# A change to a kernel

A Trainium2 kernel in Tile. Each change is traced through the code before it is run; then its result is given, and at the end why.

## The inputs

From the reference program:

~~~python
D_MODEL = 1024
BATCH = 1
SEQ = 512
DEPTH = 2
N_MIXERS = 3
PLE_DIM = 256
NORM_EPS = 1e-6
D_FF = ((8 * D_MODEL + 3 * 256 - 1) // (3 * 256)) * 256
SSD_D_INNER = 2 * D_MODEL
SSD_HEADDIM = 64
SSD_HEADS = SSD_D_INNER // SSD_HEADDIM
SSD_GROUPS = 8
SSD_STATE = 128
SSD_CONV = 5
SSD_CHUNK = 128
SSD_CONV_DIM = SSD_D_INNER + 2 * SSD_GROUPS * SSD_STATE
SSD_IN_DIM = SSD_D_INNER + SSD_CONV_DIM + 2 * SSD_HEADS
HY_WIDTH = D_MODEL
HY_SHORT = 3
HY_EMB_DIM = 33
HY_BANDS = (HY_EMB_DIM - 1) // 2
HY_FILTER_HIDDEN = 64
HY_DECAY_TARGET = 1e-2
HY_FAST_DECAY_PCT = 0.3
HY_SLOW_DECAY_PCT = 1.5
GLA_HEADS = 4
GLA_KEY_DIM = D_MODEL // 2
GLA_VALUE_DIM = D_MODEL
GLA_HEAD_K = GLA_KEY_DIM // GLA_HEADS
GLA_HEAD_V = GLA_VALUE_DIM // GLA_HEADS
GLA_GATE_RANK = 16
GLA_GATE_NORMALIZER = 16.0
GLA_CHUNK = 64
GLA_IN_DIM = 2 * GLA_KEY_DIM + 2 * GLA_VALUE_DIM + 2 * GLA_GATE_RANK
kernel_name = 'bidir_hybrid_ssd_hyena_gla_block'
~~~

The reference program's inputs, by name, type and shape:

~~~text
x: float32 [1, 512, 1024]
p: float32 [2, 1, 512, 256]
norm_mix: float32 [2, 1024]
norm_ffn: float32 [2, 1024]
norm_ple: float32 [2, 1024]
ple_gate: float32 [2, 1024, 1024]
ple_proj: float32 [2, 256, 1024]
ffn_w1: float32 [2, 1024, 2816]
ffn_w3: float32 [2, 1024, 2816]
ffn_w2: float32 [2, 2816, 1024]
final_norm: float32 [1024]
ssd_in_w: float32 [1, 1024, 6208]
ssd_conv_w: float32 [1, 5, 4096]
ssd_conv_b: float32 [1, 4096]
ssd_dt_bias: float32 [1, 2, 32]
ssd_a_log: float32 [1, 2, 32]
ssd_d: float32 [1, 32]
ssd_norm: float32 [1, 2048]
ssd_out_w: float32 [1, 2048, 1024]
hy_in_w: float32 [1, 1024, 3072]
hy_in_b: float32 [1, 3072]
hy_conv_w: float32 [1, 3, 3072]
hy_conv_b: float32 [1, 3072]
hy_f_w1: float32 [1, 33, 64]
hy_f_b1: float32 [1, 64]
hy_f_w2: float32 [1, 64, 64]
hy_f_b2: float32 [1, 64]
hy_f_w3: float32 [1, 64, 2048]
hy_sin_freq: float32 [1, 64]
hy_skip: float32 [1, 1024]
hy_out_w: float32 [1, 1024, 1024]
hy_out_b: float32 [1, 1024]
gla_in_w: float32 [0, 1024, 3104]
gla_gk_w: float32 [0, 2, 16, 512]
gla_gk_b: float32 [0, 2, 512]
gla_norm: float32 [0, 256]
gla_out_w: float32 [0, 1024, 1024]
~~~

## The kernel

This version passes the check below. Parts that the changes do not touch are left out, as marked.

~~~python
import math
from contextlib import ExitStack
import numpy as np
import concourse.bass as bass
import concourse.tile as tile
from concourse import mybir
from concourse.masks import make_identity
F32 = mybir.dt.float32
F32R = mybir.dt.float32r
AF = mybir.ActivationFunctionType
ALU = mybir.AluOpType
P = 128
T = 512
D = 1024
KD = D // P
NF = 22
EPS = 1e-6
NH = 32
NG = 8
NC = 4
TPB = 8
FF_PARTS = ((0, 7), (7, 14), (14, 22))
BIG = -1.0e30
DBG = None
def order_mk(name, ms, ks, hold=0):
    ms, ks = list(ms), list(ks)
    out = []
    for m in ms[:hold]:
        out += [(name, k, m) for k in ks[:-1]]
    out += [(name, ks[-1], m) for m in ms[:hold]]
    for m in ms[hold:]:
        out += [(name, k, m) for k in ks]
    return out
def order_ssd_in(g):
    o = []
    for m in (32 + g, 40 + g, 16 + 2 * g, 17 + 2 * g):
        o += [("ssd_in", k, m) for k in range(KD)]
    for k in range(KD):
        o += [("ssd_in", k, 2 * g), ("ssd_in", k, 2 * g + 1)]
    return o
def order_ffn_up(i, j):
    return [(f"w1_{i}", k, j) for k in range(KD)] + [(f"w3_{i}", k, j) for k in range(KD)]
def order_ffn_down(i, part):
    a, b = FF_PARTS[part]
    return order_mk(f"w2_{i}", range(KD), range(a, b), hold=2 if part == 2 else 0)
def hy_cols(c):
    return (16 + c, 8 + c, c)
SSD_SEQ = [("in", 0), ("in", 1), ("mix", 0)]
for _g in range(2, NG):
    SSD_SEQ += [("in", _g), ("mix", _g - 1)]
SSD_SEQ += [("mix", NG - 1), ("outa", 0), ("outb", 0)]
def ffn_seq():
    seq = []
    for part, (a, b) in enumerate(FF_PARTS):
        last = part == len(FF_PARTS) - 1
        first = a + (1 if part else 0)
        for j in range(first, b + (0 if last else 1)):
            seq.append(("up", j))
        seq.append(("down", part))
    return seq
def weight_order():
    o = order_mk("proj_0", range(KD), range(2))
    for kind, g in SSD_SEQ:
        if kind == "in":
            o += order_ssd_in(g)
        elif kind == "outa":
            o += order_mk("ssd_out", range(KD), range(0, 8))
        elif kind == "outb":
            o += order_mk("ssd_out", range(KD), range(8, 16), hold=2)
    for i in range(2):
        for kind, j in ffn_seq():
            o += order_ffn_up(i, j) if kind == "up" else order_ffn_down(i, j)
        o += order_mk(f"gate_{i}", range(KD), range(KD))
        if i == 0:
            o += order_mk("proj_1", range(KD), range(2))
            for c in range(KD):
                for m in hy_cols(c):
                    o += [("hy_in", k, m) for k in range(KD)]
            o += order_mk("hy_out", range(KD), range(0, 4))
            o += order_mk("hy_out", range(KD), range(4, 8), hold=2)
    return o
PAR = {}
# ... lines 83 to 91 left out
NPAR = _n
def pack_inputs(a):
# ... lines 94 to 103 left out
    W = np.zeros((nb, P, TPB, P), f)
# ... lines 105 to 108 left out
    par = np.zeros((P, NPAR), f)
    def col(name, v):
        o, w = PAR[name]
        par[:, o:o + w] = v
    def chunks(v):
        return v.reshape(-1, P).T
# ... lines 115 to 155 left out
    cs = np.stack([np.cos(np.outer(n, fr)), np.sin(np.outer(n, fr))])
# ... lines 157 to 164 left out
def body(ctx, tc, d, outT):
    nc = tc.nc
    V, A, G, PE = nc.vector, nc.scalar, nc.gpsimd, nc.tensor
    const = ctx.enter_context(tc.tile_pool(name="const", bufs=1))
    hpool = ctx.enter_context(tc.tile_pool(name="hpool", bufs=1))
    apool = ctx.enter_context(tc.tile_pool(name="apool", bufs=32))
    wpool = ctx.enter_context(tc.tile_pool(name="wpool", bufs=3))
    npool = ctx.enter_context(tc.tile_pool(name="npool", bufs=1))
    dram = ctx.enter_context(tc.tile_pool(name="dram", bufs=1, space=bass.MemoryType.DRAM))
    psum = ctx.enter_context(tc.tile_pool(name="psum", bufs=4, space=bass.MemoryType.PSUM))
    def dbg(name, ap):
        if DBG is not None and name in DBG:
            nc.sync.dma_start(DBG[name], ap)
    def mm_ps():
        return psum.tile([P, T], F32, tag="mm", name="mm_ps")
    def aux_ps():
        return psum.tile([P, T], F32, tag="aux", name="aux_ps")
    def act_tile(dt=F32R):
        return apool.tile([P, T], dt, tag="act", name="act")
    h = [hpool.tile([P, T], F32, tag=f"h{k}", name=f"h{k}") for k in range(KD)]
    par = const.tile([P, NPAR], F32, tag="par", name="par")
    nc.scalar.dma_start(par, d["par"])
    ident = const.tile([P, P], F32, tag="ident", name="ident")
    make_identity(nc, ident)
    ones = const.tile([P, P], F32, tag="ones", name="ones")
    V.memset(ones, 1.0)
    eps_t = const.tile([P, 1], F32, tag="eps", name="eps_t")
    V.memset(eps_t, EPS)
    def pc(name, i, n=1):
        o, _ = PAR[name]
        return par[:, o + i:o + i + n]
    order = weight_order()
    nblk = (len(order) + TPB - 1) // TPB
    blocks = {}
    pos = [0]
    split_mode = ["ssd"]
    def emit_block(b):
        raw = wpool.tile([P, TPB, P], F32, tag="raw", name="w_raw", bufs=3)
        nc.sync.dma_start(raw, d["W"][b])
        hi = wpool.tile([P, TPB, P], F32R, tag="hi", name="w_hi")
        lo = wpool.tile([P, TPB, P], F32R, tag="lo", name="w_lo")
        if split_mode[0] == "ssd":
            A.copy(hi, raw)
            (V if b % 2 else G).tensor_sub(lo, raw, hi.bitcast(F32))
        else:
            A.copy(hi, raw)
            V.tensor_sub(lo, raw, hi.bitcast(F32))
        blocks[b] = (hi, lo)
    def weight(key, n=1):
        t = pos[0]
        assert order[t] == key, (order[t], key)
        pos[0] += n
        b = t // TPB
        if b not in blocks:
            emit_block(b)
        hi, lo = blocks[b]
        i = t % TPB
        return hi[:, i:i + n, :].rearrange("p a b -> p (a b)"), lo[:, i:i + n, :].rearrange("p a b -> p (a b)")
    def mm3(ps, w, x, start, stop):
        (whi, wlo), (xhi, xlo) = w, x
        PE.matmul(ps, whi, xhi, start=start, stop=False)
        PE.matmul(ps, whi, xlo, start=False, stop=False)
        PE.matmul(ps, wlo, xhi, start=False, stop=stop)
    def dense(keys, rhs, evac):
        last = {}
        for n, k, m in keys:
            last[m] = k
        acc = {}
        for key in keys:
            _, k, m = key
            first = m not in acc
            if first:
                acc[m] = mm_ps()
            w = weight(key)
            mm3(acc[m], w, rhs[k], first, last[m] == k)
            if last[m] == k:
                evac(m, acc.pop(m))
    def split(src, hi=None, lo=None, scale=None):
        hi = hi if hi is not None else act_tile()
        lo = lo if lo is not None else act_tile()
        if scale is None:
            A.copy(hi, src)
            V.tensor_sub(lo, src, hi.bitcast(F32))
        else:
            A.activation(hi, src, AF.Copy, scale=scale)
            V.scalar_tensor_tensor(lo, src, scale, hi.bitcast(F32), ALU.mult, ALU.subtract)
        return hi, lo
    class Norm:
        def __init__(self, wname):
            self.wname, self.n, self.rhs = wname, 0, {}
        def add(self, k, prep=True):
            if self.n == 0:
                self.S = npool.tile([P, T], F32, tag="S", name="S")
                A.activation(self.S, h[k], AF.Square)
            else:
                sq = npool.tile([P, T], F32, tag="sq", name="sq")
                A.activation(sq, h[k], AF.Square)
                V.tensor_add(self.S, self.S, sq)
            self.n += 1
            if prep:
                self.rhs[k] = split(h[k], scale=pc(self.wname, k))
            if self.n == KD:
                self.finish()
        def finish(self):
            ps = aux_ps()
            for c in range(NC):
                PE.matmul(ps[:, c:c + 1], self.S[:, c * P:c * P + P], ones[:, 0:1], start=True, stop=True)
            self.rt = npool.tile([P, NC], F32, tag="rt", name="rt", bufs=2)
            A.activation(self.rt, ps[:, 0:NC], AF.Sqrt, scale=1.0 / D, bias=eps_t)
            V.reciprocal(self.rt, self.rt)
            dg = npool.tile([P, T], F32, tag="sq", name="dg")
            for c in range(NC):
                V.tensor_scalar_mul(dg[:, c * P:c * P + P], ident, self.rt[:, c:c + 1])
            ps = aux_ps()
            PE.matmul(ps, ones, dg, start=True, stop=True)
            self.R = npool.tile([P, T], F32, tag="R", name="R")
            A.copy(self.R, ps)
        def full(self):
            for k in range(KD):
                t = npool.tile([P, T], F32, tag="sq", name="hn")
                V.scalar_tensor_tensor(t, h[k], pc(self.wname, k), self.R, ALU.mult, ALU.mult)
                self.rhs[k] = split(t)
    Hd = dram.tile([4, P, 4, 2, 256], F32, tag="Hd", name="Hd")
    pjd = dram.tile([2, KD, P, T], F32, tag="pjd", name="pjd")
    FRd = dram.tile([2, NH, T], F32, tag="FRd", name="FRd")
    def load_split(pool, src, tag):
        hi = pool.tile([P, 2048], F32R, tag=tag + "h", name=tag + "h", bufs=1)
        lo = pool.tile([P, 2048], F32R, tag=tag + "l", name=tag + "l", bufs=1)
        for i in range(2):
            s = slice(i * TPB * P, (i + 1) * TPB * P)
            raw = wpool.tile([P, TPB * P], F32, tag="raw", name="craw", bufs=3)
            nc.scalar.dma_start(raw, src[:, s])
            A.copy(hi[:, s], raw)
            V.tensor_sub(lo[:, s], raw, hi[:, s].bitcast(F32))
        return hi, lo
    def forward(CF, mv):
        out = {}
        ch, cl = (c.rearrange("p (par cs blk f) -> p par cs blk f", par=2, cs=2, blk=2) for c in CF)
        for cs in range(2):
            for q in (1, 0):
                ps = aux_ps()
                for fch in range(2):
                    for blk in range(2):
                        fs = slice(fch * P, fch * P + P)
                        mm3(ps[:, fch * 256:fch * 256 + 256],
                            (ch[:, q, cs, blk, fs], cl[:, q, cs, blk, fs]), mv(cs, q, blk), blk == 0, blk == 1)
                out[cs, q] = ps
        return out
    def parity(pool, tag, bufs, pss, outs):
        for cs in range(2):
            o = pool.tile([P, T], F32, tag=tag, name="par_o", bufs=bufs)
            A.copy(o, pss[cs, 1])
            V.tensor_add(outs[2 * cs], pss[cs, 0], o)
            if cs == 0:
                V.tensor_sub(outs[1], pss[cs, 0], o)
            else:
                V.tensor_sub(outs[3], o, pss[cs, 0])
    def sine(k, src):
        magic = 12582912.0
        V.tensor_scalar(k, src, 1.0 / (2 * math.pi), magic, ALU.mult, ALU.add)
        V.tensor_scalar_add(k, k, -magic)
        c1 = 6.28125
        c2 = float(np.float32(np.floor((2 * math.pi - c1) * 2 ** 22) / 2 ** 22))
        c3 = 2 * math.pi - c1 - c2
        for c in (c1, c2, c3):
            V.scalar_tensor_tensor(src, k, -c, src, ALU.mult, ALU.add)
        lim = float(np.nextafter(np.float32(math.pi), np.float32(0)))
        V.tensor_scalar(src, src, lim, -lim, ALU.min, ALU.max)
        A.activation(src, src, AF.Sin)
    def hyena_filters(pool):
        m_ = lambda: pool.tile([P, T], F32, tag="m", name="m", bufs=2)
        zT = m_()[:33]
        nc.scalar.dma_start(zT, d["zT"])
        w1 = pool.tile([33, 64], F32, tag="w1", name="w1")
        nc.scalar.dma_start(w1, d["hw1"])
        w2 = pool.tile([64, P], F32, tag="w2", name="w2")
        nc.scalar.dma_start(w2, d["hw2"])
        hp = pool.tile([P, 3], F32, tag="hp", name="hp")
        nc.scalar.dma_start(hp, d["hp"])
        w3 = pool.tile([P, 2048], F32, tag="eo", name="w3")
        nc.scalar.dma_start(w3, d["hw3"])
        w3h = pool.tile([P, 2048], F32R, tag="w3h", name="w3h")
        w3l = pool.tile([64, 2048], F32R, tag="w3l", name="w3l")
        A.copy(w3h, w3)
        V.tensor_sub(w3l, w3[:64], w3h[:64].bitcast(F32))
        CF = load_split(pool, d["CF"], "CF")
        yield
        ps = aux_ps()
# ... lines 353 to 357 left out
        ps = aux_ps()
        PE.matmul(ps, w2, a1, start=True, stop=True)
# ... lines 360 to 362 left out
        hh = pool.tile([P, T], F32R, tag="hh", name="hh")
        A.copy(hh, a2)
        hl = pool.tile([P, T], F32R, tag="hl", name="hl")
# ... lines 366 to 368 left out
        for q in range(4):
            dec = pool.tile([P, 4, 256], F32, tag="dec", name="dec")
            nc.scalar.dma_start(dec, d["dec"][q])
            eo = pool.tile([P, 4, 2, 256], F32, tag="eo", name="eo")
            for b in range(4):
# ... lines 374 to 378 left out
                ft = pool.tile([P, 2, 256], F32, tag="ft", name="ft", bufs=2)
# ... lines 380 to 385 left out
            eh = pool.tile([P, 4, 2, 256], F32R, tag="eh", name="eh")
            el = pool.tile([P, 4, 2, 256], F32R, tag="el", name="el")
            A.copy(eh, eo)
            V.tensor_sub(el, eo, eh.bitcast(F32))
            yield
            pss = forward(CF, lambda cs, par_, blk: (eh[:, par_ * 2 + blk, cs], el[:, par_ * 2 + blk, cs]))
            Ht = pool.tile([P, 4, T], F32, tag="eo", name="Ht")
            parity(pool, "ft", 2, pss, [Ht[:, j] for j in range(4)])
            nc.scalar.dma_start(Hd[q].rearrange("p a b c -> p a (b c)"), Ht)
            yield
    def ple_proj(pool, i, tags):
        pr = {}
        for k in range(2):
            raw = pool.tile([P, T], F32, tag=tags[0], name="ppr", bufs=tags[3])
            nc.scalar.dma_start(raw, d["pT"][i, k])
            pp = pool.tile([P, 2, T], F32R, tag=tags[1][k], name="pp", bufs=tags[2])
            pr[k] = split(raw, pp[:, 0], pp[:, 1])
        def evac(m, ps):
            t = pool.tile([P, T], F32, tag=tags[0], name="ppo", bufs=tags[3])
            A.copy(t, ps)
            nc.scalar.dma_start(pjd[i, m], t)
        dense(order_mk(f"proj_{i}", range(KD), range(2)), pr, evac)
    def ssd(next_norm):
        pool = sctx.enter_context(tc.tile_pool(name="ssd", bufs=1))
        ple_proj(pool, 0, ("pre", ("FB", "FB"), 4, 2))
        nm = Norm("nmix0")
        for k in range(KD):
            nc.sync.dma_start(h[k], d["xT"][k])
        for k in range(KD):
            nm.add(k, prep=False)
        nm.full()
        wdt = pool.tile([P, KD, 64], F32, tag="y", name="wdt", bufs=3)
        nc.scalar.dma_start(wdt, d["wdt"])
        tri = pool.tile([P, 2, P], F32, tag="tri", name="tri")
        nc.scalar.dma_start(tri, d["tri"])
        for k in range(KD):
            G.tensor_scalar_mul(wdt[:, k], wdt[:, k], pc("nmix0", k))
        ps = aux_ps()
        for c in range(NC):
            for k in range(KD):
                PE.matmul(ps[:, c * 64:c * 64 + 64], h[k][:, c * P:c * P + P], wdt[:, k], start=k == 0, stop=k == KD - 1)
        rt = nm.rt
        def sm(name):
            return pool.tile([P, NC, 64], F32, tag=name, name=name)
        u = pool.tile([P, NC, 64], F32, tag="M", name="dtt", bufs=4)
        for c in range(NC):
            V.scalar_tensor_tensor(u[:, c], ps[:, c * 64:c * 64 + 64], rt[:, c:c + 1], pc("dtb", 0, 64), ALU.mult, ALU.add)
        na = pool.tile([P, NC, 64], F32, tag="M", name="dtt", bufs=4)
        V.scalar_tensor_tensor(na, u, -1.0, u, ALU.mult, ALU.min)
        e = pool.tile([P, NC, 64], F32, tag="M", name="dtt", bufs=4)
        A.activation(e, na, AF.Exp)
        V.tensor_scalar_add(na, e, 2.0)
        V.reciprocal(na, na)
# ... lines 439 to 442 left out
        q = pool.tile([P, NC, 64], F32, tag="M", name="dtt", bufs=4)
# ... lines 444 to 451 left out
        aa = pool.tile([P, 64], F32, tag="aa", name="aa")
# ... lines 453 to 455 left out
        for dr in range(2):
# ... lines 457 to 459 left out
            fr = pool.tile([32, T], F32, tag="pre", name="fr", bufs=2)
# ... lines 461 to 465 left out
        ps = aux_ps()
        pcol = ps[:, 0:256].rearrange("p (c x) -> p c x", c=NC)
        for dr in range(2):
# ... lines 469 to 472 left out
        bcol = sm("bcol")
# ... lines 474 to 478 left out
        wS = sm("wS")
        A.copy(wS, ptot)
        V.tensor_add(wS, wS, bcol)
        A.activation(wS, wS, AF.Exp)
        yT = {}
        def mix_in(g):
            t = {}
            for key, m in (("B", 32 + g), ("C", 40 + g), ("x0", 16 + 2 * g), ("x1", 17 + 2 * g)):
                c = m - 16
                ps = mm_ps()
                for k in range(KD):
                    mm3(ps, weight(("ssd_in", k, m)), nm.rhs[k], k == 0, k == KD - 1)
                pre = pool.tile([P, T], F32, tag="pre", name="pre", bufs=2)
                A.activation(pre, ps, AF.Identity, bias=pc("cb", c), scale=pc("cw", 5 * c + 2))
                for j in (0, 1, 3, 4):
                    o = j - 2
                    a, b = max(0, -o), T - max(0, o)
                    V.scalar_tensor_tensor(pre[:, a:b], ps[:, a + o:b + o], pc("cw", 5 * c + j), pre[:, a:b], ALU.mult, ALU.add)
                t[key] = pool.tile([P, T], F32, tag="s" + key, name="s" + key, bufs=2 if key == "C" else 1)
                A.activation(t[key], pre, AF.Silu)
            pz = [mm_ps(), mm_ps()]
            for k in range(KD):
                whi, wlo = weight(("ssd_in", k, 2 * g), 2)
                xhi, xlo = nm.rhs[k]
                for c in range(NC):
                    o = pz[c // 2][:, (c % 2) * 256:(c % 2) * 256 + 256]
                    cs = slice(c * P, c * P + P)
                    PE.matmul(o, xhi[:, cs], whi, start=k == 0 and c % 2 == 0, stop=False)
                    PE.matmul(o, xhi[:, cs], wlo, start=False, stop=False)
                    PE.matmul(o, xlo[:, cs], whi, start=False, stop=k == KD - 1 and c % 2 == 1)
            t["z"] = pool.tile([P, NC, 256], F32, tag="z", name="z", bufs=2)
            for i in range(2):
                A.activation(t["z"][:, 2 * i:2 * i + 2].rearrange("p c x -> p (c x)"), pz[i], AF.Silu)
            return t
        def mix(g, t, ssq, slot):
            Bc, Cc = t["B"], t["C"]
            ps = aux_ps().rearrange("p (c x) -> p c x", c=NC)
            for c in range(NC):
                PE.transpose(ps[:, c], Bc[:, c * P:c * P + P], ident)
            BT = npool.tile([P, NC, P], F32, tag="S", name="BT")
            A.copy(BT, ps)
            XT = pool.tile([P, NC, 256], F32, tag="XT", name="XT")
# ... lines 521 to 529 left out
            CB = npool.tile([P, NC, P], F32, tag="R", name="CB")
            A.copy(CB, ps)
            xw = pool.tile([P, 6, 256], F32, tag="xw", name="xw")
            for dr in range(2):
                V.tensor_mul(xw.rearrange("p (c a) (h x) -> p a c h x", a=2, h=4)[:, dr], X4[:, dr:dr + 3],
                             wS[:, dr:dr + 3, dr * 32 + 4 * g:dr * 32 + 4 * g + 4].unsqueeze(3).broadcast_to([P, 3, 4, 64]))
            pS = {}
            ST = pool.tile([P, 6, 256], F32, tag="ST", name="ST")
            def si(c, dr):
                return 2 * c - 1 + dr
            def eLh(c, dr):
                return eL[:, c, dr * 32 + 4 * g:dr * 32 + 4 * g + 4].unsqueeze(2).broadcast_to([P, 4, 64])
            def contribution(c):
                pS[c] = aux_ps().rearrange("p (a x) -> p a x", a=2)
                a, b = (0, 1) if c == 0 else (5, 6) if c == 3 else (2 * c - 1, 2 * c + 1)
                PE.matmul(pS[c][:, 0:b - a], BT[:, c], xw[:, a:b], start=True, stop=True)
            def carry(c, dr):
                n = c + 1 if dr == 0 else c - 1
                tmp = pool.tile([P, 256], F32, tag="stt", name="stt", bufs=2)
                G.tensor_mul(tmp.rearrange("p (h x) -> p h x", h=4), ST[:, si(c, dr)].rearrange("p (h x) -> p h x", h=4), eLh(c, dr))
                V.tensor_add(ST[:, si(n, dr)], tmp, pS[c][:, 1 - dr])
# ... lines 551 to 560 left out
            y = pool.tile([P, NC, 256], F32, tag="y", name="y", bufs=3)
            dsk = pc("dsk", 4 * g, 4).unsqueeze(1).unsqueeze(3).broadcast_to([P, NC, 4, 64])
            G.tensor_mul(y.rearrange("p c (h x) -> p c h x", h=4), X4, dsk)
            M = []
            for j in range(4):
                hd = 4 * g + j
                FB = pool.tile([P, 2, T], F32, tag="FB", name="FB", bufs=4)
                nc.sync.dma_start(FB, FRd[:, hd].partition_broadcast(P))
                for dr in range(2):
                    G.affine_select(FB[:, dr], FB[:, dr], pattern=[[0, NC], [1 - 2 * dr, P]], compare_op=ALU.is_ge,
                                    fill=BIG, base=0, channel_multiplier=2 * dr - 1)
                    for c in range(NC):
                        e = FB[:, dr, c * P:c * P + P]
                        A.activation(e, e, AF.Exp, bias=bcol[:, c, dr * 32 + hd:dr * 32 + hd + 1])
                m = pool.tile([P, T], F32, tag="M", name="M", bufs=4)
                V.tensor_add(m, FB[:, 0], FB[:, 1])
                V.tensor_mul(m, m, CB.rearrange("p c x -> p (c x)"))
                M.append(m)
            for cp in range(2):
                ps = aux_ps().rearrange("p (c x) -> p c x", c=2)
                for ci in range(2):
                    c = 2 * cp + ci
                    for j in range(4):
                        PE.matmul(ps[:, ci, j * 64:j * 64 + 64], M[j][:, c * P:c * P + P], XT[:, c, j * 64:j * 64 + 64],
                                  start=True, stop=True)
                V.tensor_add(y[:, 2 * cp:2 * cp + 2], y[:, 2 * cp:2 * cp + 2], ps)
            for c in range(NC):
                a, b = (1, 2) if c == 0 else (0, 1) if c == 3 else (0, 2)
                ps = aux_ps().rearrange("p (a x) -> p a x", a=2)
                PE.matmul(ps[:, a:b], Cc[:, c * P:c * P + P], ST[:, si(c, a):si(c, b)], start=True, stop=True)
                yo = npool.tile([P, 2, 4, 64], F32, tag="sq", name="yo")
                ef = eF[:, c].rearrange("p (a x) -> p a x", a=2)[:, a:b, 4 * g:4 * g + 4].unsqueeze(3).broadcast_to([P, b - a, 4, 64])
                V.tensor_mul(yo[:, a:b], ps.rearrange("p a (h x) -> p a h x", h=4)[:, a:b], ef)
                for i in range(a, b):
                    V.tensor_add(y[:, c], y[:, c], yo[:, i].rearrange("p h x -> p (h x)"))
            if g == 0:
                dbg("y0", y)
            V.tensor_mul(y, y, t["z"])
            for c in range(NC):
                junk = pool.tile([P, 256], F32, tag="stt", name="junk", bufs=2)
                A.activation(junk, y[:, c], AF.Square, accum_out=ssq[:, slot, c:c + 1])
            return y
        def finish(pair, ys, ssq):
            rs = pool.tile([P, 2, NC], F32, tag="rs", name="rs", bufs=2)
            A.activation(rs, ssq, AF.Sqrt, scale=1.0 / 256, bias=eps_t)
            V.reciprocal(rs, rs)
            for n, g in enumerate(pair):
                y = ys[g]
                for c in range(NC):
                    V.tensor_scalar_mul(y[:, c], y[:, c], rs[:, n, c:c + 1])
                for i in range(2):
                    ps = aux_ps()
                    for c in range(NC):
                        PE.transpose(ps[:, c * P:c * P + P], y[:, c, i * P:i * P + P], ident)
                    yT[2 * g + i] = split(ps, scale=pc("ssdn", 2 * g + i))
        def out_a():
            def evac(m, ps):
                V.tensor_add(h[m], h[m], ps)
            dense(order_mk("ssd_out", range(KD), range(0, 8)), yT, evac)
        def out_b():
            def evac(m, ps):
                V.tensor_add(h[m], h[m], ps)
                next_norm.add(m)
            dense(order_mk("ssd_out", range(KD), range(8, 16), hold=2), yT, evac)
        ts_, ys = {}, {}
        ssq = None
        for kind, g in SSD_SEQ:
            if kind == "in":
                ts_[g] = mix_in(g)
            elif kind == "mix":
                if g % 2 == 0:
                    ssq = pool.tile([P, 2, NC], F32, tag="ssq", name="ssq", bufs=2)
                ys[g] = mix(g, ts_.pop(g), ssq, g % 2)
                if g % 2 == 1:
                    finish((g - 1, g), ys, ssq)
            elif kind == "outa":
                out_a()
            else:
                out_b()
    def ffn(i, nm, next_norm, side=iter(())):
        with tc.tile_pool(name=f"ffn{i}", bufs=2) as pool:
            gs = {}
            for kind, j in ffn_seq():
                if kind == "up":
                    pa, pb = [], []
                    def evac(m, ps):
                        pa.append(ps)
                    dense([(f"w1_{i}", k, j) for k in range(KD)], nm.rhs, evac)
                    dense([(f"w3_{i}", k, j) for k in range(KD)], nm.rhs, evac)
                    a = pool.tile([P, T], F32, tag="fa", name="fa")
                    V.tensor_mul(a, pa[0], nm.R)
                    A.activation(a, a, AF.Silu)
                    b = pool.tile([P, T], F32, tag="fb", name="fb")
                    V.tensor_mul(b, pa[1], nm.R)
                    V.tensor_mul(b, b, a)
                    gs[j] = split(b)
                    next(side, None)
                else:
                    lastp = j == len(FF_PARTS) - 1
                    def evac(m, ps):
                        V.tensor_add(h[m], h[m], ps)
                        if lastp:
                            next_norm.add(m)
                    dense(order_ffn_down(i, j), gs, evac)
    def ple(i, nm, next_norm, prep):
        with tc.tile_pool(name=f"ple{i}", bufs=2) as pool:
            def evac(m, ps):
                pj = pool.tile([P, T], F32, tag="pj", name="pj", bufs=3)
                nc.scalar.dma_start(pj, pjd[i, m])
                a = pool.tile([P, T], F32, tag="pa", name="pa")
                V.tensor_mul(a, ps, nm.R)
                A.activation(a, a, AF.Sigmoid)
                V.tensor_mul(a, a, pj)
                V.tensor_add(h[m], h[m], a)
                next_norm.add(m, prep=prep)
            dense(order_mk(f"gate_{i}", range(KD), range(KD)), nm.rhs, evac)
    def hyena(nm, next_norm):
        pool = hctx.enter_context(tc.tile_pool(name="hy", bufs=1))
        ple_proj(pool, 1, ("tmp", ("uh", "ul"), 1, 5))
        nm.full()
        CF = load_split(pool, d["CF"], "CF")
        CI = load_split(pool, d["CI"], "CI")
        cih, cil = (c.rearrange("p (fch par cs t) -> p fch par cs t", fch=2, par=2, cs=2) for c in CI)
        w3_ = pc("hcw", 0, 72).rearrange("p (m j) -> p m j", j=3)
        cb = pool.tile([P, 24], F32, tag="cbx", name="cbx")
        e0 = pool.tile([P, 24], F32, tag="e0", name="e0")
        e2 = pool.tile([P, 24], F32, tag="e2", name="e2")
# ... lines 688 to 694 left out
        def conv(m, dst):
            ps = mm_ps()
            for k in range(KD):
                mm3(ps, weight(("hy_in", k, m)), nm.rhs[k], k == 0, k == KD - 1)
            A.activation(dst, ps, AF.Identity, bias=cb[:, m:m + 1], scale=pc("hcw", 3 * m + 1))
            V.scalar_tensor_tensor(dst[:, 1:T], ps[:, 0:T - 1], pc("hcw", 3 * m), dst[:, 1:T], ALU.mult, ALU.add)
            V.scalar_tensor_tensor(dst[:, 0:T - 1], ps[:, 1:T], pc("hcw", 3 * m + 2), dst[:, 0:T - 1], ALU.mult, ALU.add)
            V.tensor_sub(dst[:, 0:1], dst[:, 0:1], e0[:, m:m + 1])
            V.tensor_sub(dst[:, T - 1:T], dst[:, T - 1:T], e2[:, m:m + 1])
        def half(par_first):
            return par_first.rearrange("p (j a) -> p a j", a=2)
        def project(c):
            v = pool.tile([P, T], F32, tag="tmp", name="hv", bufs=5)
            conv(16 + c, v)
            x1 = pool.tile([P, T], F32, tag="tmp", name="hx1", bufs=5)
            conv(8 + c, x1)
            us[c] = act_tile(F32)
            V.tensor_mul(us[c].rearrange("p (a j) -> p a j", a=2), half(v), half(x1))
            x0s[c] = act_tile(F32)
            conv(c, x0s[c])
        def out(ks, hold, last):
            def evac(m, ps):
                if last:
                    V.scalar_tensor_tensor(h[m], ps, pc("hob", m), h[m], ALU.add, ALU.add)
                    next_norm.add(m)
                else:
                    V.tensor_add(h[m], h[m], ps)
            dense(order_mk("hy_out", range(KD), ks, hold=hold), yh, evac)
        def convolve(q):
            Ht = pool.tile([P, 4, T], F32, tag="Ht", name="Ht")
            nc.scalar.dma_start(Ht, Hd[q].rearrange("p a b c -> p a (b c)"))
            uh = pool.tile([P, 4, 256], F32R, tag="uh", name="uh")
            ul = pool.tile([P, 4, 256], F32R, tag="ul", name="ul")
            for ci in range(2):
                u = us[2 * q + ci]
                ps = aux_ps().rearrange("p (b x) -> p b x", b=4)
                for b in range(4):
                    PE.transpose(ps[:, b], u[:, b * P:b * P + P], ident)
                split(ps, uh[:, :, ci * P:ci * P + P], ul[:, :, ci * P:ci * P + P])
            pss = forward(CF, lambda cs, par_, blk: (uh[:, par_ * 2 + blk], ul[:, par_ * 2 + blk]))
            U = pool.tile([P, 4, T], F32, tag="U", name="U")
            parity(pool, "tmp", 5, pss, [U[:, j] for j in range(4)])
            for j in range(2):
                t1, t2 = (pool.tile([P, T], F32, tag="tmp", name="ht", bufs=5) for _ in range(2))
                a, b = U[:, j], U[:, 2 + j]
                G.tensor_mul(t1, b, Ht[:, 2 + j])
                V.tensor_mul(t2, b, Ht[:, j])
                V.tensor_mul(b, a, Ht[:, j])
                V.tensor_sub(b, b, t1)
                V.tensor_mul(a, a, Ht[:, 2 + j])
                V.tensor_add(a, a, t2)
            PQ = {}
            for par_ in range(2):
                for cs in range(2):
                    w = pool.tile([P, T], F32, tag="tmp", name="pq", bufs=5)
                    op = V.tensor_add if cs == par_ else V.tensor_sub
                    op(w, U[:, 2 - 2 * cs], U[:, 3 - 2 * cs])
                    hi = pool.tile([P, T], F32R, tag=f"ph{par_}{cs}", name="ph")
                    lo = pool.tile([P, T], F32R, tag=f"pl{par_}{cs}", name="pl")
                    PQ[par_, cs] = split(w, hi, lo)
            return PQ
        def back(q, PQ):
            for ci in range(2):
                c = 2 * q + ci
                ps = aux_ps()
                for par_ in range(2):
                    n = 0
                    for cs in range(2):
                        for fch in range(2):
                            fs = slice(fch * 256 + ci * P, fch * 256 + ci * P + P)
                            mm3(ps[:, par_ * 256:par_ * 256 + 256], (PQ[par_, cs][0][:, fs], PQ[par_, cs][1][:, fs]),
                                (cih[:, fch, par_, cs], cil[:, fch, par_, cs]), n == 0, n == 3)
                            n += 1
                t1 = pool.tile([P, T], F32, tag="tmp", name="hyv", bufs=5)
                V.scalar_tensor_tensor(t1, us[c], pc("hskip", c), ps, ALU.mult, ALU.add)
                y = pool.tile([P, T], F32, tag="tmp", name="hyy", bufs=5)
                V.tensor_mul(half(y), t1.rearrange("p (a j) -> p a j", a=2), half(x0s[c]))
                yh[c] = split(y)
        pq = {}
        for q in range(4):
            project(2 * q)
            project(2 * q + 1)
            if q > 1:
                back(q - 2, pq.pop(q - 2))
            if q:
                pq[q - 1] = convolve(q - 1)
        back(2, pq.pop(2))
        pq[3] = convolve(3)
        out(range(0, 4), 0, False)
        back(3, pq.pop(3))
# ... lines 785 to 789 left out
    with tc.tile_pool(name="hf", bufs=1) as fpool:
# ... lines 791 to 803 left out
def kernel(**inputs):
# ... lines 805 to 808 left out
    d = {n: nc.dram_tensor(n, v.shape, mybir.dt.from_np(v.dtype), kind="ExternalInput").ap() for n, v in arrays.items()}
    outT = nc.dram_tensor("outT", (KD, P, T), F32, kind="ExternalOutput").ap()
# ... lines 811 to 817 left out
~~~

## The check

Each version is built for the chip and then run in the instruction-level simulator with its race detector on. The run must end, and the outputs must be finite and agree with the reference within bounds. A version can fail by a data race, a semaphore race, a deadlock, NaN or inf, wrong values, a read of memory that it has not written, or a refusal by the build. The simulator fills memory that was never written with NaN and refuses most reads of bytes that still belong to an earlier tile. Tile gives a tile its slot at its first write; tiles of one tag take their slots in the order in which the code first writes them, while other ready work may be reordered; a deadlock over slots is found when the kernel is built.

## Change 1, to the kernel above

~~~diff
--- before.py
+++ after.py
@@ -45,10 +45,6 @@
     return order_mk(f"w2_{i}", range(KD), range(a, b), hold=2 if part == 2 else 0)
 def hy_cols(c):
     return (16 + c, 8 + c, c)
-SSD_SEQ = [("in", 0), ("in", 1), ("mix", 0)]
-for _g in range(2, NG):
-    SSD_SEQ += [("in", _g), ("mix", _g - 1)]
-SSD_SEQ += [("mix", NG - 1), ("outa", 0), ("outb", 0)]
 def ffn_seq():
     seq = []
     for part, (a, b) in enumerate(FF_PARTS):
@@ -60,13 +56,10 @@
     return seq
 def weight_order():
     o = order_mk("proj_0", range(KD), range(2))
-    for kind, g in SSD_SEQ:
-        if kind == "in":
-            o += order_ssd_in(g)
-        elif kind == "outa":
-            o += order_mk("ssd_out", range(KD), range(0, 8))
-        elif kind == "outb":
-            o += order_mk("ssd_out", range(KD), range(8, 16), hold=2)
+    for g in range(NG):
+        o += order_ssd_in(g)
+    o += order_mk("ssd_out", range(KD), range(0, 8))
+    o += order_mk("ssd_out", range(KD), range(8, 16), hold=2)
     for i in range(2):
         for kind, j in ffn_seq():
             o += order_ffn_up(i, j) if kind == "up" else order_ffn_down(i, j)
@@ -197,18 +190,16 @@
     nblk = (len(order) + TPB - 1) // TPB
     blocks = {}
     pos = [0]
-    split_mode = ["ssd"]
+    ssd_blocks = (2, 2 + 6 * NG)
+    def pool_lo(b):
+        return ssd_blocks[0] <= b < ssd_blocks[1] and b % 2 == 0
     def emit_block(b):
         raw = wpool.tile([P, TPB, P], F32, tag="raw", name="w_raw", bufs=3)
         nc.sync.dma_start(raw, d["W"][b])
         hi = wpool.tile([P, TPB, P], F32R, tag="hi", name="w_hi")
         lo = wpool.tile([P, TPB, P], F32R, tag="lo", name="w_lo")
-        if split_mode[0] == "ssd":
-            A.copy(hi, raw)
-            (V if b % 2 else G).tensor_sub(lo, raw, hi.bitcast(F32))
-        else:
-            A.copy(hi, raw)
-            V.tensor_sub(lo, raw, hi.bitcast(F32))
+        A.copy(hi, raw)
+        (G if pool_lo(b) else V).tensor_sub(lo, raw, hi.bitcast(F32))
         blocks[b] = (hi, lo)
     def weight(key, n=1):
         t = pos[0]
@@ -257,7 +248,7 @@
                 self.S = npool.tile([P, T], F32, tag="S", name="S")
                 A.activation(self.S, h[k], AF.Square)
             else:
-                sq = npool.tile([P, T], F32, tag="sq", name="sq")
+                sq = npool.tile([P, T], F32, tag="sq", name="sq", bufs=2)
                 A.activation(sq, h[k], AF.Square)
                 V.tensor_add(self.S, self.S, sq)
             self.n += 1
@@ -272,7 +263,7 @@
             self.rt = npool.tile([P, NC], F32, tag="rt", name="rt", bufs=2)
             A.activation(self.rt, ps[:, 0:NC], AF.Sqrt, scale=1.0 / D, bias=eps_t)
             V.reciprocal(self.rt, self.rt)
-            dg = npool.tile([P, T], F32, tag="sq", name="dg")
+            dg = npool.tile([P, T], F32, tag="sq", name="dg", bufs=2)
             for c in range(NC):
                 V.tensor_scalar_mul(dg[:, c * P:c * P + P], ident, self.rt[:, c:c + 1])
             ps = aux_ps()
@@ -281,7 +272,7 @@
             A.copy(self.R, ps)
         def full(self):
             for k in range(KD):
-                t = npool.tile([P, T], F32, tag="sq", name="hn")
+                t = npool.tile([P, T], F32, tag="sq", name="hn", bufs=2)
                 V.scalar_tensor_tensor(t, h[k], pc(self.wname, k), self.R, ALU.mult, ALU.mult)
                 self.rhs[k] = split(t)
     Hd = dram.tile([4, P, 4, 2, 256], F32, tag="Hd", name="Hd")
@@ -335,9 +326,9 @@
         m_ = lambda: pool.tile([P, T], F32, tag="m", name="m", bufs=2)
         zT = m_()[:33]
         nc.scalar.dma_start(zT, d["zT"])
-        w1 = pool.tile([33, 64], F32, tag="w1", name="w1")
+        w1 = pool.tile([33, 64], F32, tag="ft", name="w1", bufs=2)
         nc.scalar.dma_start(w1, d["hw1"])
-        w2 = pool.tile([64, P], F32, tag="w2", name="w2")
+        w2 = pool.tile([64, P], F32, tag="ft", name="w2", bufs=2)
         nc.scalar.dma_start(w2, d["hw2"])
         hp = pool.tile([P, 3], F32, tag="hp", name="hp")
         nc.scalar.dma_start(hp, d["hp"])
@@ -416,7 +407,7 @@
         nm.full()
         wdt = pool.tile([P, KD, 64], F32, tag="y", name="wdt", bufs=3)
         nc.scalar.dma_start(wdt, d["wdt"])
-        tri = pool.tile([P, 2, P], F32, tag="tri", name="tri")
+        tri = pool.tile([P, 2, P], F32, tag="stt", name="tri", bufs=2)
         nc.scalar.dma_start(tri, d["tri"])
         for k in range(KD):
             G.tensor_scalar_mul(wdt[:, k], wdt[:, k], pc("nmix0", k))
@@ -481,6 +472,8 @@
         V.tensor_add(wS, wS, bcol)
         A.activation(wS, wS, AF.Exp)
         yT = {}
+        def si(c, dr):
+            return 2 * c - 1 + dr
         def mix_in(g):
             t = {}
             for key, m in (("B", 32 + g), ("C", 40 + g), ("x0", 16 + 2 * g), ("x1", 17 + 2 * g)):
@@ -495,7 +488,9 @@
                     a, b = max(0, -o), T - max(0, o)
                     V.scalar_tensor_tensor(pre[:, a:b], ps[:, a + o:b + o], pc("cw", 5 * c + j), pre[:, a:b], ALU.mult, ALU.add)
                 t[key] = pool.tile([P, T], F32, tag="s" + key, name="s" + key, bufs=2 if key == "C" else 1)
-                A.activation(t[key], pre, AF.Silu)
+                t["last"] = A.activation(t[key], pre, AF.Silu)
+            return t
+        def mix_z(g, t):
             pz = [mm_ps(), mm_ps()]
             for k in range(KD):
                 whi, wlo = weight(("ssd_in", k, 2 * g), 2)
@@ -509,8 +504,7 @@
             t["z"] = pool.tile([P, NC, 256], F32, tag="z", name="z", bufs=2)
             for i in range(2):
                 A.activation(t["z"][:, 2 * i:2 * i + 2].rearrange("p c x -> p (c x)"), pz[i], AF.Silu)
-            return t
-        def mix(g, t, ssq, slot):
+        def mix_pre(g, t):
             Bc, Cc = t["B"], t["C"]
             ps = aux_ps().rearrange("p (c x) -> p c x", c=NC)
             for c in range(NC):
@@ -535,8 +529,6 @@
                              wS[:, dr:dr + 3, dr * 32 + 4 * g:dr * 32 + 4 * g + 4].unsqueeze(3).broadcast_to([P, 3, 4, 64]))
             pS = {}
             ST = pool.tile([P, 6, 256], F32, tag="ST", name="ST")
-            def si(c, dr):
-                return 2 * c - 1 + dr
             def eLh(c, dr):
                 return eL[:, c, dr * 32 + 4 * g:dr * 32 + 4 * g + 4].unsqueeze(2).broadcast_to([P, 4, 64])
             def contribution(c):
@@ -561,7 +553,9 @@
             y = pool.tile([P, NC, 256], F32, tag="y", name="y", bufs=3)
             dsk = pc("dsk", 4 * g, 4).unsqueeze(1).unsqueeze(3).broadcast_to([P, NC, 4, 64])
             G.tensor_mul(y.rearrange("p c (h x) -> p c h x", h=4), X4, dsk)
-            M = []
+            t.update(XT=XT, CB=CB, ST=ST, y=y)
+        def mix_exp(g, t):
+            M = t["M"] = []
             for j in range(4):
                 hd = 4 * g + j
                 FB = pool.tile([P, 2, T], F32, tag="FB", name="FB", bufs=4)
@@ -571,11 +565,13 @@
                                     fill=BIG, base=0, channel_multiplier=2 * dr - 1)
                     for c in range(NC):
                         e = FB[:, dr, c * P:c * P + P]
-                        A.activation(e, e, AF.Exp, bias=bcol[:, c, dr * 32 + hd:dr * 32 + hd + 1])
+                        t["elast"] = A.activation(e, e, AF.Exp, bias=bcol[:, c, dr * 32 + hd:dr * 32 + hd + 1])
                 m = pool.tile([P, T], F32, tag="M", name="M", bufs=4)
                 V.tensor_add(m, FB[:, 0], FB[:, 1])
-                V.tensor_mul(m, m, CB.rearrange("p c x -> p (c x)"))
+                V.tensor_mul(m, m, t["CB"].rearrange("p c x -> p (c x)"))
                 M.append(m)
+        def mix_rest(g, t, ssq, slot):
+            Cc, XT, ST, M, y = t["C"], t["XT"], t["ST"], t["M"], t["y"]
             for cp in range(2):
                 ps = aux_ps().rearrange("p (c x) -> p c x", c=2)
                 for ci in range(2):
@@ -588,7 +584,7 @@
                 a, b = (1, 2) if c == 0 else (0, 1) if c == 3 else (0, 2)
                 ps = aux_ps().rearrange("p (a x) -> p a x", a=2)
                 PE.matmul(ps[:, a:b], Cc[:, c * P:c * P + P], ST[:, si(c, a):si(c, b)], start=True, stop=True)
-                yo = npool.tile([P, 2, 4, 64], F32, tag="sq", name="yo")
+                yo = npool.tile([P, 2, 4, 64], F32, tag="sq", name="yo", bufs=2)
                 ef = eF[:, c].rearrange("p (a x) -> p a x", a=2)[:, a:b, 4 * g:4 * g + 4].unsqueeze(3).broadcast_to([P, b - a, 4, 64])
                 V.tensor_mul(yo[:, a:b], ps.rearrange("p a (h x) -> p a h x", h=4)[:, a:b], ef)
                 for i in range(a, b):
@@ -624,19 +620,33 @@
             dense(order_mk("ssd_out", range(KD), range(8, 16), hold=2), yT, evac)
         ts_, ys = {}, {}
         ssq = None
-        for kind, g in SSD_SEQ:
-            if kind == "in":
-                ts_[g] = mix_in(g)
-            elif kind == "mix":
+        for g in range(NG + 1):
+            t, tp = ts_.get(g), None
+            if g < NG:
+                t = ts_[g] = mix_in(g)
+            if g:
+                tp = ts_.pop(g - 1)
+                if g < NG:
+                    with tc.issue_after(t["last"].ins):
+                        mix_exp(g - 1, tp)
+                else:
+                    mix_exp(g - 1, tp)
+            if g < NG:
+                if g:
+                    with tc.issue_after(tp["elast"].ins):
+                        mix_z(g, t)
+                else:
+                    mix_z(g, t)
+            if g:
+                if g % 2:
+                    ssq = pool.tile([P, 2, NC], F32, tag="ssq", name="ssq", bufs=2)
+                ys[g - 1] = mix_rest(g - 1, tp, ssq, (g - 1) % 2)
                 if g % 2 == 0:
-                    ssq = pool.tile([P, 2, NC], F32, tag="ssq", name="ssq", bufs=2)
-                ys[g] = mix(g, ts_.pop(g), ssq, g % 2)
-                if g % 2 == 1:
-                    finish((g - 1, g), ys, ssq)
-            elif kind == "outa":
-                out_a()
-            else:
-                out_b()
+                    finish((g - 2, g - 1), ys, ssq)
+            if g < NG:
+                mix_pre(g, t)
+        out_a()
+        out_b()
     def ffn(i, nm, next_norm, side=iter(())):
         with tc.tile_pool(name=f"ffn{i}", bufs=2) as pool:
             gs = {}
@@ -674,13 +684,11 @@
                 V.tensor_add(h[m], h[m], a)
                 next_norm.add(m, prep=prep)
             dense(order_mk(f"gate_{i}", range(KD), range(KD)), nm.rhs, evac)
+            if i == 0:
+                ple_proj(pool, 1, ("pr", ("pp", "pp"), 2, 2))
     def hyena(nm, next_norm):
         pool = hctx.enter_context(tc.tile_pool(name="hy", bufs=1))
-        ple_proj(pool, 1, ("tmp", ("uh", "ul"), 1, 5))
         nm.full()
-        CF = load_split(pool, d["CF"], "CF")
-        CI = load_split(pool, d["CI"], "CI")
-        cih, cil = (c.rearrange("p (fch par cs t) -> p fch par cs t", fch=2, par=2, cs=2) for c in CI)
         w3_ = pc("hcw", 0, 72).rearrange("p (m j) -> p m j", j=3)
         cb = pool.tile([P, 24], F32, tag="cbx", name="cbx")
         e0 = pool.tile([P, 24], F32, tag="e0", name="e0")
@@ -704,9 +712,9 @@
         def half(par_first):
             return par_first.rearrange("p (j a) -> p a j", a=2)
         def project(c):
-            v = pool.tile([P, T], F32, tag="tmp", name="hv", bufs=5)
+            v = pool.tile([P, T], F32, tag="tmp", name="hv", bufs=4)
             conv(16 + c, v)
-            x1 = pool.tile([P, T], F32, tag="tmp", name="hx1", bufs=5)
+            x1 = pool.tile([P, T], F32, tag="tmp", name="hx1", bufs=4)
             conv(8 + c, x1)
             us[c] = act_tile(F32)
             V.tensor_mul(us[c].rearrange("p (a j) -> p a j", a=2), half(v), half(x1))
@@ -733,9 +741,9 @@
                 split(ps, uh[:, :, ci * P:ci * P + P], ul[:, :, ci * P:ci * P + P])
             pss = forward(CF, lambda cs, par_, blk: (uh[:, par_ * 2 + blk], ul[:, par_ * 2 + blk]))
             U = pool.tile([P, 4, T], F32, tag="U", name="U")
-            parity(pool, "tmp", 5, pss, [U[:, j] for j in range(4)])
+            parity(pool, "tmp", 4, pss, [U[:, j] for j in range(4)])
             for j in range(2):
-                t1, t2 = (pool.tile([P, T], F32, tag="tmp", name="ht", bufs=5) for _ in range(2))
+                t1, t2 = (pool.tile([P, T], F32, tag="tmp", name="ht", bufs=4) for _ in range(2))
                 a, b = U[:, j], U[:, 2 + j]
                 G.tensor_mul(t1, b, Ht[:, 2 + j])
                 V.tensor_mul(t2, b, Ht[:, j])
@@ -746,7 +754,7 @@
             PQ = {}
             for par_ in range(2):
                 for cs in range(2):
-                    w = pool.tile([P, T], F32, tag="tmp", name="pq", bufs=5)
+                    w = pool.tile([P, T], F32, tag="tmp", name="pq", bufs=4)
                     op = V.tensor_add if cs == par_ else V.tensor_sub
                     op(w, U[:, 2 - 2 * cs], U[:, 3 - 2 * cs])
                     hi = pool.tile([P, T], F32R, tag=f"ph{par_}{cs}", name="ph")
@@ -765,15 +773,19 @@
                             mm3(ps[:, par_ * 256:par_ * 256 + 256], (PQ[par_, cs][0][:, fs], PQ[par_, cs][1][:, fs]),
                                 (cih[:, fch, par_, cs], cil[:, fch, par_, cs]), n == 0, n == 3)
                             n += 1
-                t1 = pool.tile([P, T], F32, tag="tmp", name="hyv", bufs=5)
+                t1 = pool.tile([P, T], F32, tag="tmp", name="hyv", bufs=4)
                 V.scalar_tensor_tensor(t1, us[c], pc("hskip", c), ps, ALU.mult, ALU.add)
-                y = pool.tile([P, T], F32, tag="tmp", name="hyy", bufs=5)
+                y = pool.tile([P, T], F32, tag="tmp", name="hyy", bufs=4)
                 V.tensor_mul(half(y), t1.rearrange("p (a j) -> p a j", a=2), half(x0s[c]))
                 yh[c] = split(y)
         pq = {}
         for q in range(4):
             project(2 * q)
             project(2 * q + 1)
+            if q == 0:
+                CF = load_split(pool, d["CF"], "CF")
+                CI = load_split(pool, d["CI"], "CI")
+                cih, cil = (c.rearrange("p (fch par cs t) -> p fch par cs t", fch=2, par=2, cs=2) for c in CI)
             if q > 1:
                 back(q - 2, pq.pop(q - 2))
             if q:
~~~

### Trace

1. Hunks in order.
- `SSD_SEQ` is removed; `weight_order` now emits `order_ssd_in(g)` for g = 0..7 and then both `ssd_out` halves.
- `split_mode` gives way to `pool_lo(b)`, which picks GpSimd or VectorE for the `lo` split.
- npool tag `sq` (`sq`, `dg`, `hn`, `yo`) gets `bufs=2`.
- `w1` and `w2` move to hf tag `ft`; `tri` moves to ssd tag `stt`; `si` is hoisted.
- `mix_in` loses its z part to `mix_z`; `mix` becomes `mix_pre`, `mix_exp`, `mix_rest`.
- The driver loop runs g = 0..8 with two `issue_after` blocks.
- `ple_proj(…, 1, …)` moves from `hyena` to the end of `ple(0)`, with tags `pr` and `pp`.
- `load_split` of CF and CI moves after `project(1)`; hyena tag `tmp` goes from 5 to 4 slots.

2. Does the weight stream still match its consumer? `weight` asserts `order[t] == key`. Group g emits B, C, x0, x1 (32 keys), then 16 z keys. Consumption is: g=0 `mix_in(0)`, `mix_z(0)`; g=1 `mix_in(1)`, `mix_exp(0)` (no weights), `mix_z(1)`; and so on to g=7. At g=8 both weight consumers are skipped by `if g < NG`, and `out_a`, `out_b` follow. The sequences agree. After `gate_0` the order has `proj_1`, then `hy_in`; `ple(0)` calls `ple_proj` after its `dense`, so those agree too.

3. Block numbers: proj_0 has 16 keys, so 2 blocks; each group has 48, so 6. `ssd_blocks = (2, 50)` is exactly the SSD input. The GpSimd `tensor_sub` reads and writes SBUF only.

4. Names. `split_mode` is gone; no printed line other than those replaced uses it. Body lines 785 to 803 are partly unseen, so an assignment there cannot be excluded. `t.update(XT=…, CB=…, ST=…, y=y)` and `t["M"]` supply all that `mix_rest` unpacks; C comes from `mix_in`, z from `mix_z`. `eF`, `bcol` and `si` are at ssd scope or are closed over. `X4` is used only in `mix_pre`, where it is made.

5. Slots across the skewed loop, at a middle trip g=3. `mix_in(3)` writes sB (1 slot); B(2) was last read in `mix_pre(2)`, on the previous trip. sx0 and sx1 are last read by the partly unseen XT lines of the same function. sC has 2 slots: C(2) is still wanted by `mix_rest(2)`, and C(1) ended in `mix_rest(1)` on trip 2. z: `mix_z(3)` writes while z(2) lives; 2 slots suffice. M: `mix_exp(2)` writes four after `mix_rest(1)` read its four. CB(2) is read in `mix_exp(2)`, before `mix_pre(3)` rewrites tag `R`. XT and ST (1 slot each) are read in `mix_rest(2)`, before `mix_pre(3)` writes them. y: at trip 3, y(2) and y(3) live; at trip 4, `finish((2, 3))` runs before y(4) is made. Three slots are enough.

6. ssq: trip 1 allocates and fills slot 0, trip 2 fills slot 1 and calls `finish((0, 1))`; trip 7 allocates, and trip 8 ends with `finish((6, 7))`. `rs` reads both halves only after both are written.

7. Could `issue_after` close a cycle? The first block places the Exps of group g-1 behind the last Silu of `mix_in(g)`. That Silu needs sx1's slot (freed in `mix_pre(g-1)`), mm banks and weight blocks, none of which depends on `mix_exp(g-1)`. The second block places the ACT work of `mix_z(g)`, including `A.copy(hi, raw)` for its two blocks, behind `elast`. `elast` needs FB slots, freed by `V.tensor_add(m, …)`; it needs neither z(g) nor the held weight blocks. All targets are ACT activations traced earlier, so the edges point backwards only. The weight tags keep code order: blocks of `mix_in(g+1)` come after those of `mix_z(g)`. No cycle forms.

8. Banks: mm has 4 slots. `mix_in` opens one at a time and `pz` holds two until its Silus. The accumulation flags in `mix_z` are as before: `start` only on the first write in each bank, and the odd-c columns find cleared bits and overwrite, a form the Trainium skill's PSUM page permits for disjoint columns.

9. `tri` in `stt`: 2*128*4 = 1024 bytes, the same as `stt`. Its reads lie in unseen cumulative-sum lines; the printed mix code masks with `affine_select` and never names `tri`. With `tri` read only there, its slot is free before the second carry. `w1` and `w2` in `ft`: `w2` is read by `PE.matmul(ps, w2, a1, …)`, before the q loop writes `ft`. `w1` presumably feeds the unseen first layer. Two slots hold the two tiles.

10. `ple_proj` in `ple0`: `pr` raw tiles 0 and 1 take two slots and are released by their splits; `ppo` follows in rotation, released by the store. `pp` has two slots for two tiles live through the dense. `pjd[1]` is stored before `ple(1)` loads it.

11. Hyena with 4 `tmp` slots: `project` holds v and x1; `parity` one at a time; the j loop t1 and t2; `back` t1 and y. At most two are needed at once in code order. `CF` and `cih` are bound at q=0; the first `convolve` is at q=1 and the first `back` at q=2. craw uses `raw` in code order and drains through A.copy and VectorE.

12. Space, in bytes. Common: apool 65536, hpool 16384, wpool 36864, npool about 8256, ident and ones 1024, eps 32, par perhaps 2000 (`NPAR` unseen): about 130100. ffn0 with hf: ft 4096, m 4096, eo, w3h, w3l 24576, CF 16384, hh and hl 4096, dec 4096, eh and el 16384, hp 32, plus ffn 8192: about 81950, total near 212050. If hf spans ffn0, the limit by the Trainium skill's SBUF page is about 208 KiB.

13. ssd: pre 4096, FB 16384, y 12288, M 8192, sB to sx1 10240, z 8192, XT 4096, xw 6144, ST 6144, stt 2048, about four 1024-byte statistics and some hundreds more: near 82300, total near 212400. This too is just under. Growth is 2048 for `sq`, less 1024 for `tri` here and less 768 for `w1`/`w2` in hf. Hyena gains 2048 and loses 2048 in `tmp`. The exact total cannot be formed because `NPAR` and some tags are unseen; what can be summed fits narrowly.

14. Correction to step 9: w1's reads were called presumable; the shape [33, 64] against `zT` with 33 rows supports the first layer, and no printed later line names `w1`.

15. Weighing: no printed line shows a cycle, a lost value or a stale read. Residual risks are space by a few hundred bytes, then an unseen `split_mode` use. The riskiest new access is the held z split, closed by `elast` depending on nothing in `mix_z(g)`. The forecast is that it passes.

Verdict before the run: it passes the check (chance of passing: 76 in 100).

### Result

The version deadlocked.

~~~text
DeadlockException: Deadlock detected!
Tile FB_4031 (needed by I-4032, InstDMACopy from kernel.py::562) is waiting for a slot of tag 'FB' (without tag= or offset=, a tile's tag is its name) of pool 'ssd' (bufs=4); all of that tag's slots are held by FB_3735, FB_3754, FB_3773, FB_3792.
Tile act_3489 (needed by I-3491, InstActivation from kernel.py::240) is waiting for a slot of tag 'act' (without tag= or offset=, a tile's tag is its name) of pool 'apool' (bufs=32); all of that tag's slots are held by act_1589, act_1590, act_1598, act_1599, act_1611, act_1612, act_1620, act_1621, act_252, act_253, act_2539, act_2540, act_2548, act_2549, act_2561, act_2562, act_2570, act_2571, act_258, act_259, act_264, act_265, act_270, act_271, act_276, act_277, act_282, act_283, act_288, act_289, act_294, act_295.
Tile aux_ps_3524 (needed by I-3525, InstMatmult from kernel.py::511) is waiting for a slot of tag 'aux' of pool 'psum' (bufs=4); all of that tag's slots are held by aux_ps_3484, aux_ps_3493, aux_ps_3506, aux_ps_3515.
Tile w_raw_4238 (needed by I-4239, InstDMACopy from kernel.py::198) is waiting for a slot of tag 'raw' of pool 'wpool' (bufs=3); all of that tag's slots are held by w_raw_3813, w_raw_3867, w_raw_4206.
Tile sB_3616 (needed by I-3617, InstActivation from kernel.py::491) is waiting for a slot of tag 'sB' (without tag= or offset=, a tile's tag is its name) of pool 'ssd' (bufs=1); all of that tag's slots are held by sB_3118.
Tile sx0_3694 (needed by I-3695, InstActivation from kernel.py::491) is waiting for a slot of tag 'sx0' (without tag= or offset=, a tile's tag is its name) of pool 'ssd' (bufs=1); all of that tag's slots are held by sx0_3196.
Tile pre_3727 (needed by I-3728, InstActivation from kernel.py::485) is waiting for a slot of tag 'pre' (without tag= or offset=, a tile's tag is its name) of pool 'ssd' (bufs=2); all of that tag's slots are held by pre_3610, pre_3688.
[cut]
~~~

## Trying a fix

The 32 `act` slots hold 16 `nm.rhs` tiles and eight each from `finish((0, 1))` and `finish((2, 3))`. `act_3489` is the first split of `finish((4, 5))`, whose transposes hold all four `aux` slots. So `aux_ps_3524`, the first of `mix_pre(6)`, waits, and `sB_3118` and `sx0_3196` stay held. The last Silu of `mix_in(7)` cannot run. The `issue_after` blocks put the Exps of `mix_exp(6)` behind it and the weight copies of `mix_z(7)` behind `elast`; yet only those z matmuls release `nm.rhs`. Formerly they could run ahead. The message is cut. A repair must put `finish((4, 5))` after `mix_z(7)` but before `mix_pre(7)` takes a y slot and before `ssq` is rebound. This keeps both ordering blocks; the earlier pairs fit in `act` as they stand.

~~~diff
--- before.py
+++ after.py
@@ -638,9 +638,11 @@
                 else:
                     mix_z(g, t)
+            if g == NG - 1:
+                finish((g - 3, g - 2), ys, ssq)
             if g:
                 if g % 2:
                     ssq = pool.tile([P, 2, NC], F32, tag="ssq", name="ssq", bufs=2)
                 ys[g - 1] = mix_rest(g - 1, tp, ssq, (g - 1) % 2)
-                if g % 2 == 0:
+                if g % 2 == 0 and g != NG - 2:
                     finish((g - 2, g - 1), ys, ssq)
             if g < NG:
~~~

With no `finish` between them, `mix_pre(6)` gets `aux`, the Silus and Exps follow, and `mix_z(7)` releases 16 `act` slots before eight are requested. The last pair brings `yT` to exactly 32. y(4), y(5) and y(6) fill three y slots, and y(7) comes after the finish. `ssq` still names the tile of groups 4 and 5. The patch adds no bytes. The moved hyena loads, which this deadlock may have hidden, remain the main risk. Chance of passing: 77 in 100.

The patched version passed the check.

The run confirms that moving `finish((4, 5))` cures the deadlock with both `issue_after` blocks kept, and that nothing hidden behind it fails the check; the patched version was not run on a chip. It gives up the earlier place of that pair's `finish`. "A repair must put `finish((4, 5))` after `mix_z(7)`" is too strong: by the code, placing it directly after `mix_pre(6)` also breaks the cycle, though no run tested that.

## Why change 1 failed

The rule that decides: a tile may wait for a full tag only if the work that frees the tag can run without that tile. It follows from slots being given at first write, in code order within a tag, together with edges that hold work back. Before the change no edge tied group 7's z matmuls to its Silus: the `mm` slots sufficed for them to finish and release `nm.rhs` while Silus still waited.

On a chip. The build stops while the instructions are being ordered, so no program exists and nothing reaches a chip.

The trace in hindsight. Step 7 went wrong. It says of `elast` that "it needs neither z(g) nor the held weight blocks", of the needs of the last Silu "none of which depends on `mix_exp(g-1)`", and then "No cycle forms"; on trip 7 all three are false. It noticed that the edge holds `A.copy(hi, raw)`, and that the last Silu needs a slot "freed in `mix_pre(g-1)`", but never asked what `mix_pre(g-1)` waits for. That edges point to instructions traced earlier proves nothing, because slot waits can point forward in the code.

No step counted the `act` tiles against their slots; step 12 counts only the bytes of `apool`. The third `finish`, on trip 6, brings the demand to 40 against `bufs=32`. Steps 5 and 6 followed tags of `ssd`, and `R`, through the trips but left out `act` and `aux`; of the PSUM tags step 8 covered only `mm`. Step 15 calls the held z split closed on the same unchecked claim, and its "no printed line shows a cycle" is false too. The space that steps 12 and 13 feared did not fail: the patched version, which adds no tile, passed.

To carry over. When `issue_after` is put round a helper, list every instruction on that engine inside it, weight-block copies included, and follow the slot waits of the target forward as well as back. Count each shared tag that is full across trips, here `act` at 16 + 8 + 8, and ask which held work must free it.
